# A change to a kernel

A Trainium2 kernel in Tile. Each change is traced through the code before it is run; then its result is given, and at the end why.

## The inputs

From the reference program:

~~~python
D_MODEL = 1024
BATCH = 1
SEQ = 256
DEPTH = 2
CHUNK = 64
Q_BLOCK = 128
EPS = 1e-6
MAX_OFFSET = 4096
HG_HEADS = 4
HG_DK = 128
HG_DV = 128
HG_WIDTH = HG_HEADS * HG_DV
MLA_HEADS = 8
MLA_NOPE = 64
MLA_ROPE = 32
MLA_V = 64
MLA_Q_LORA = 384
MLA_KV_LORA = 256
MLA_DQK = MLA_NOPE + MLA_ROPE
MLA_WIDTH = MLA_HEADS * MLA_V
ROPE_BASE = 10000.0
N_EXPERTS = 16
N_GROUPS = 4
EXPERTS_PER_GROUP = N_EXPERTS // N_GROUPS
TOPK_GROUPS = 1
TOP_K = 2
D_EXPERT = 512
IN_SIZES = (HG_HEADS * HG_DK,
            HG_HEADS * HG_DK,
            HG_HEADS * HG_DV,
            HG_WIDTH,
            MLA_Q_LORA,
            MLA_KV_LORA,
            MLA_ROPE,
            2 * D_MODEL)
IN_COLS = int(sum(IN_SIZES))
IN_SPLITS = tuple(int(v) for v in np.cumsum(IN_SIZES)[:-1])
kernel_name = "hybrid_hgrn2_mla_grouped_moe_adaln"
_drawn_inputs = setup_inputs
def setup_inputs(seed: int = 0) -> dict:
    key = jax.random.key(seed)
    ks = jax.random.split(key, 24)
    f32 = jnp.float32
    D = D_MODEL
    def nrm(k, shape, scale):
        return jax.random.normal(k, shape, f32) * scale
    positions = (jax.random.randint(ks[2], (BATCH, 1), 0, MAX_OFFSET, dtype=jnp.int32)
                 + jnp.arange(SEQ, dtype=jnp.int32)[None, :]).astype(jnp.int32)
    return {
        "x": nrm(ks[0], (BATCH, SEQ, D), 1.0),
        "c": nrm(ks[1], (BATCH, D), 1.0),
        "positions": positions,
        "ada_w": nrm(ks[3], (DEPTH, D, 6 * D), 0.5 * D ** -0.5),
        "ada_b": nrm(ks[4], (DEPTH, 6 * D), 0.02),
        "norm1_g": 1.0 + nrm(ks[5], (DEPTH, D), 0.02),
        "w_in": nrm(ks[6], (DEPTH, D, IN_COLS), D ** -0.5),
        "hg_lb_logits": nrm(ks[7], (DEPTH, HG_HEADS * HG_DK), 1.0),
        "hg_norm_g": 1.0 + nrm(ks[8], (DEPTH, HG_WIDTH), 0.02),
        "q_norm_g": 1.0 + nrm(ks[9], (DEPTH, MLA_Q_LORA), 0.02),
        "w_q_up": nrm(ks[10], (DEPTH, MLA_Q_LORA, MLA_HEADS * MLA_DQK), MLA_Q_LORA ** -0.5),
        "kv_norm_g": 1.0 + nrm(ks[11], (DEPTH, MLA_KV_LORA), 0.02),
        "w_kv_up": nrm(ks[12], (DEPTH, MLA_KV_LORA, MLA_HEADS * (MLA_NOPE + MLA_V)), MLA_KV_LORA ** -0.5),
        "w_br_a": nrm(ks[13], (DEPTH, HG_WIDTH, D), HG_WIDTH ** -0.5),
        "w_br_b": nrm(ks[14], (DEPTH, MLA_WIDTH, D), MLA_WIDTH ** -0.5),
        "w_out": nrm(ks[15], (DEPTH, D, D), D ** -0.5),
        "norm2_g": 1.0 + nrm(ks[16], (DEPTH, D), 0.02),
        "w_router": nrm(ks[17], (D, N_EXPERTS), D ** -0.5),
        "router_bias": nrm(ks[18], (N_EXPERTS,), 0.01),
        "w_gate": nrm(ks[19], (DEPTH, N_EXPERTS, D, D_EXPERT), D ** -0.5),
        "w_up": nrm(ks[20], (DEPTH, N_EXPERTS, D, D_EXPERT), D ** -0.5),
        "w_down": nrm(ks[21], (DEPTH, N_EXPERTS, D_EXPERT, D), D_EXPERT ** -0.5),
        "final_g": 1.0 + nrm(ks[22], (D,), 0.02),
    }
def setup_inputs(seed=0):
    import zlib
    import numpy as np
    out = dict(_drawn_inputs(seed))
    spreads = {}
    factors = {'norm1_g': 4.41,
     'hg_lb_logits': 3.821,
     'hg_norm_g': 3.752,
     'q_norm_g': 4.211,
     'kv_norm_g': 6.71,
     'final_g': 8.104,
     'norm2_g': 2.849}
    for name, (base, spread) in spreads.items():
        noise = np.random.default_rng([zlib.crc32(name.encode()), seed]).standard_normal(out[name].shape)
        drawn = base * np.exp(spread * noise) if base else spread * noise
        out[name] = __import__('jax').numpy.asarray(drawn.astype(out[name].dtype))
    for name, factor in factors.items():
        out[name] = (out[name] * factor).astype(out[name].dtype)
    return out
~~~

## The kernel

This version passes the check below. Parts that the changes do not touch are left out, as marked.

~~~python
from contextlib import ExitStack
import numpy as np
import concourse.bass as bass
import concourse.tile as tile
from concourse import mybir
from concourse._compat import with_exitstack
F32 = mybir.dt.float32
F32R = mybir.dt.float32r
U8 = mybir.dt.uint8
BF16 = mybir.dt.bfloat16
I32 = mybir.dt.int32
AF = mybir.ActivationFunctionType
ALU = mybir.AluOpType
AX = mybir.AxisListType
ENG = mybir.EngineType
P = 128
T = 256
NT = T // P
D = 1024
J = D // P
DEPTH = 2
EPS = 1e-6
HEADS = 4
LEVELS = (1, 2, 4, 8, 16, 32, 64)
MH = 8
NOPE = 64
ROPE = 32
DQK = NOPE + ROPE
MV = 64
QL = 384
KVL = 256
E = 16
NG = 4
CAP = 64
F = 512
FJ = F // P
IN_COLS = 4768
C_Q, C_F, C_V, C_HG, C_CQ, C_KV, C_KR, C_G = 0, 512, 1024, 1536, 2048, 2432, 2688, 2720
N_LAT = QL + KVL + ROPE
NW = 4
SEC = 8192
HALF = SEC // 2
QUART = SEC // 4
QD = D // 4
BIG = 1e30
MAGIC = 12582912.0
INV2PI = 0.15915494309189535
PI2_A, PI2_B, PI2_C = 6.28125, 0.0019350051879882812, 3.019916e-07
PI_F = 3.1415925
_VEC = [("ident", P), ("iota", CAP), ("mb", 64), ("swap", P), ("inv", 1), ("sgn", 1), ("four", 1), ("lt4", 16),
# ... lines 51 to 53 left out
_AT = {}
for _n, _w in _VEC:
    _AT[_n] = (sum(w for m, w in _VEC[:len(_AT)]), _w)
N_VEC = sum(w for _, w in _VEC)
N_MSK = P * (len(LEVELS) + 2)
SECTIONS = ("qf", "vg", "ga", "gb", "br", "out")
def _constants():
# ... lines 61 to 63 left out
    c["iota"] = np.tile(1 + np.arange(CAP), (P, 1))
# ... lines 65 to 72 left out
    c["lt4"] = np.tile((k[None, :] < k[:, None]).reshape(1, 16), (P, 1))
# ... lines 74 to 79 left out
def _rows(w, lead=0):
    *a, r, n = w.shape
    k = r // P
    w = w.reshape(*a, k, P, n)
    return np.moveaxis(w, -2, -3)
def _lay_out(v):
    parts, msk = _constants()
    def cols(a):
        a = a.reshape(-1, P)
        return a.T
# ... lines 90 to 98 left out
    def pick(*spans):
        return np.concatenate([w_in[..., a:b] for a, b in spans], axis=-1)
# ... lines 101 to 117 left out
    xT = np.moveaxis(v["x"][0].reshape(T, J, P), 0, 2).transpose(1, 0, 2)
# ... lines 119 to 122 left out
def _ap(t, dims):
    return bass.AP(tensor=t.tensor, offset=t.offset, ap=[t.ap[0]] + [list(d) for d in dims])
@with_exitstack
def trunk(ctx: ExitStack, tc: tile.TileContext, x, pos, vec_in, msk_in, lat_in, wb, wq_in, wkv_in, ada_in, we,
          out, stop=None):
    nc = tc.nc
    pe, ve, ac, gp = nc.tensor, nc.vector, nc.scalar, nc.gpsimd
    one = ctx.enter_context(tc.tile_pool(name="one", bufs=1))
    wk = ctx.enter_context(tc.tile_pool(name="wk", bufs=1))
    ps = ctx.enter_context(tc.tile_pool(name="ps", bufs=8, space=bass.MemoryType.PSUM))
    uid = [0]
    def nm(s):
        uid[0] += 1
        return f"{s}_{uid[0]}"
    def bank():
        return ps.tile([P, 512], F32, tag="bank", name=nm("bank"))
    def t2(name, shape=None, dt=F32):
        return wk.tile(shape or [P, 2, T], dt, tag="t2", bufs=6, name=nm(name))
    def solo(tag, shape, dt=F32):
        return wk.tile(shape, dt, tag=tag, bufs=1, name=nm(tag))
    def mm(o, l, r, start, stop):
        pe.matmul(o, l, r, start=start, stop=stop)
    size = {t: HALF for t in ("A0", "A1", "B0", "B1", "C0", "C1", "x0", "x1")}
    size.update(r0=QUART, r1=QUART, vm=QUART // 2, attn=QUART // 2)
    free = set(size) - {"vm", "attn"}
    blocked = {"B1", "C0", "C1", "x0", "x1"}
    held = {}
    def fetch(key, tag, src, at=0, cuts=1):
        assert tag in free, (key, tag)
        free.discard(tag)
        n = src.shape[-1]
        t = wk.tile([P, size[tag]], F32, tag=tag, bufs=1, name=nm("_".join(map(str, key)) + tag))
        o = t if len(src.shape) == 2 else t.rearrange("p (q n) -> p q n", n=n)
        for c in range(cuts):
            c = slice(c * n // cuts, (c + 1) * n // cuts)
            nc.sync.dma_start(o[..., c], src[..., c])
        held.setdefault(key, []).append((at, t, tag))
    vec = one.tile([P, N_VEC], F32, name="vec")
    nc.sync.dma_start(vec, vec_in)
    def v_(name, i=0, n=None):
        o, w = _AT[name]
        return vec[:, o + i:o + (i + n if n else w)]
    xT = one.tile([P, J, T], F32, name="xT")
    for j in range(0, J, 4):
        ac.dma_start(xT[:, j:j + 4, :], x[:, j:j + 4, :])
    posi = solo("vm", [P, T], I32)
    ac.dma_start(posi, bass.AP(tensor=pos.tensor, offset=pos.offset, ap=[[0, P], [1, T]]))
    msk = one.tile([P, len(LEVELS) + 1, P], U8, name="msk")
    ident, swap = v_("ident"), v_("swap")
    first = [(1, wk.tile([P, HALF], F32, tag="C0", bufs=1, name="sc1a"), 0),
             (1, wk.tile([P, HALF], F32, tag="C1", bufs=1, name="sc1b"), 2),
             (0, wk.tile([P, HALF], F32, tag="x0", bufs=1, name="sh1a"), 0),
             (0, wk.tile([P, HALF], F32, tag="x1", bufs=1, name="sh1b"), 2)]
    for i, t, q in first:
        nc.sync.dma_start(t.rearrange("p (q n) -> p q n", q=2), ada_in[0, i, q:q + 2].rearrange("q p n -> p q n"))
    ada_at = {0: [(0, 2), (0, 3), (0, 4), (0, 5), (1, 0), (1, 1)], 1: [(1, 2), (1, 3), (1, 4), (1, 5)]}
    todo, atodo, layer = [], [], [-1]
    for l in range(DEPTH):
        todo.append([("sec", l, n, h) for n in ("lat",) + SECTIONS for h in range(2)])
        todo.append([("moe", l, p, i, h) for p in range(E // 2) for i in range(3) for h in range(2)
                     if (p, i, h) != (0, 0, 0)])
    def issue():
        while todo and not todo[0]:
            todo.pop(0)
        for n, part in enumerate(todo[:2]):
            while part:
                key = part[0]
                if key[0] == "sec":
                    tags = ("A0", "A1", "B0") if key[2] in ("lat", "qf") else ("A0", "A1")
                elif key[1] > layer[0] or n and todo[0] and (todo[0][0][0] == "moe" or todo[0][0][2] in ("lat", "qf")):
                    break
                else:
                    tags = ("B0", "B1", "C0", "C1", "x0", "x1") + (() if n and todo[0] else ("A0", "A1"))
                s = [t for t in tags if t in free and t not in blocked]
                if not s:
                    break
                part.pop(0)
                if key[0] == "sec":
                    _, l, name, h = key
                    fetch(key, s[0], lat_in[l, h] if name == "lat" else wb[l, SECTIONS.index(name), h])
                else:
                    _, l, p, i, h = key
                    fetch(key[:4], s[0], we[l, p, i][:, h * HALF:(h + 1) * HALF], h * HALF,
                          cuts=2 if p == E // 2 - 1 else 1)
            if part and part[0][0] == "moe":
                break
        while atodo:
            key = atodo[0]
            tags = ("r0", "r1") if len(atodo) % 2 else ("B1",)
            if not free.issuperset(tags):
                break
            for n, t in enumerate(tags):
# ... lines 215 to 217 left out
    def early(l):
        at = 0
        for t in ("vm", "attn", "r1"):
            free.add(t)
            fetch(("moe", l, 0, 0), t, we[l, 0, 0][:, at:at + size[t]], at)
            at += size[t]
    def take(*key):
        return held[key][0][1]
    def done(*key):
        free.update(tag for _, _, tag in held.pop(key))
        issue()
    def spent(l, p, i, upto):
        keep = []
        for at, t, tag in held["moe", l, p, i]:
            if at + t.shape[1] <= upto:
                free.add(tag)
            else:
                keep.append((at, t, tag))
        held["moe", l, p, i] = keep
        issue()
    def own(*tags):
        for t in tags:
            assert t in free, t
            blocked.add(t)
    def disown(*tags):
        blocked.difference_update(tags)
        issue()
    def section(l, name):
        def cols(k, c):
            w = take("sec", l, name, c // 512).rearrange("p (k n) -> p k n", k=J)
            return w[:, k:k + 4, c % 512:c % 512 + P]
        return cols
    def expert(l, p, i, j, q, c0):
        n = F if i < 2 else D
        o = (2 * j + q) * n + c0
        at, t, _ = max((x for x in held["moe", l, p, i] if x[0] <= o), key=lambda x: x[0])
        return t[:, o - at:o - at + 512]
    ones = one.tile([P, P], F32, name="ones")
    gp.memset(ones, 1.0)
    epsb = one.tile([P, 1], F32, name="epsb")
    gp.memset(epsb, EPS)
    onesb = one.tile([P, P], BF16, name="onesb")
    gp.memset(onesb, 1.0)
    ca = one.tile([P, J], F32, name="ca")
    ac.activation(ca, v_("c"), AF.Silu)
    mod = [one.tile([P, 6, J], F32, name=f"mod{l}") for l in range(DEPTH)]
    def ada_sum(l, s, q, w, part):
        b = bank()
        for j in range(J):
            g = 32 * (j % 4)
            pe.matmul(b[g:g + 32, :QD], ca[:, j:j + 1].to_broadcast([P, 32]), w[:, j * QD:(j + 1) * QD],
                      start=j < 4, stop=j >= 4, tile_position=(0, g))
        ac.copy(part, b[:, :QD])
        return l, s, q, part, v_("four")
    def ada_finish(l, s, q, part, col):
        b = bank()
        for j in range(2):
            mm(b[:, j:j + 1], part[:, j * P:(j + 1) * P], col, True, True)
        ve.tensor_add(mod[l][:, s, 2 * q:2 * q + 2], b[:, :2], v_("adab", (l * 6 + s) * J + 2 * q, 2))
    def ada_steps(sections, cycle):
        last = []
        for l, s, q in ((*a, q) for a in sections for q in (0, 2)):
            we, wo = (t[:, i * QUART:(i + 1) * QUART] for _, t, g in held["ada", l, s, q]
                      for i in range(t.shape[1] // QUART))
            acc = wk.tile([P, 2, QD], F32, tag="acc", bufs=2, name=nm("acc"))
            wj = we.rearrange("p (j n) -> p j n", j=J)
            gp.tensor_tensor(wj, wj, ca.unsqueeze(2).to_broadcast([P, J, QD]), ALU.mult)
            for k in (4, 2, 1):
                k *= QD
                gp.tensor_tensor(we[:, :k] if k > QD else acc[:, 0], we[:, :k], we[:, k:2 * k], ALU.add)
            yield
            for j in range(J):
                wj, cj, a = wo[:, j * QD:(j + 1) * QD], ca[:, j:j + 1], acc[:, 1]
                if j:
                    ve.scalar_tensor_tensor(a, wj, cj, a, op0=ALU.mult, op1=ALU.add)
                else:
                    ve.tensor_scalar(a, wj, cj, None, op0=ALU.mult)
                if j % 2:
                    yield
            for a in last:
                ada_finish(*a)
            last = [(l, s, q + i, acc[:, i], ones[:, 0:1]) for i in range(2)]
            for _ in range(cycle - 5):
                yield
            done("ada", l, s, q)
        for a in last:
            ada_finish(*a)
    def warm(col, func=AF.Sqrt):
        w = wk.tile([P, 1], F32, tag="warm", bufs=2, name=nm("warm"))
        ac.activation(w, col, func, bias=epsb, scale=0.0)
    def rstd_x(src):
        b = bank()
        s = t2("sq")
        ac.activation(s, src[:, 0:2, :], AF.Square)
        for q in range(1, 4):
            sq = t2("sq")
            ac.activation(sq, src[:, 2 * q:2 * q + 2, :], AF.Square)
            ve.tensor_add(s, s, sq)
        for j in range(2):
            mm(b[:, :T], ones, s[:, j, :], j == 0, j == 1)
        r = t2("rstd", [P, T])
        ac.activation(r, b[:, :T], AF.Sqrt, bias=epsb, scale=1.0 / D)
        ve.reciprocal(r, r)
        return r
    def split(hi, lo, src, eng=ve):
        ac.copy(hi, src)
        eng.tensor_tensor(lo, src, hi, ALU.subtract)
    def modulated(src, g, sc, sh, put):
        a = wk.tile([P, J], F32, tag="acol", bufs=2, name=nm("acol"))
        ve.scalar_tensor_tensor(a, sc, 1.0, g, op0=ALU.add, op1=ALU.mult)
        r = rstd_x(src)
        for j in range(0, J, 2):
            h = put(j)
            ve.tensor_mul(h, src[:, j:j + 2, :], r.unsqueeze(1).to_broadcast([P, 2, T]))
            for i in range(2):
                ac.activation(h[:, i, :], h[:, i, :], AF.Identity, bias=sh[:, j + i:j + i + 1],
                              scale=a[:, j + i:j + i + 1])
            put(j, h)
    for i, t, q in first:
        for c in range(t.shape[1] // QUART):
            part = wk.tile([P, QD], F32, tag="acc", bufs=2, name=nm("part"))
            ada_finish(*ada_sum(0, i, q + c, t[:, c * QUART:(c + 1) * QUART], part))
    lb = one.tile([P, 2, HEADS], F32, name="lb")
    oml = one.tile([P, 2, HEADS], F32, name="oml")
    tri = one.tile([P, P], BF16, name="tri")
    cosT = one.tile([P, T], F32, name="cosT")
    sinT = one.tile([P, T], F32, name="sinT")
    def setup():
        lbt = t2("lbt", [P, 4, HEADS])
        lbe, lbm, lbs = lbt[:, 0:2], lbt[:, 2], lbt[:, 3]
        lg = v_("lbl").rearrange("p (l h) -> p l h", l=2)
        ve.tensor_max(lbm, lg[:, 0], lg[:, 1])
        for l in range(2):
            ve.tensor_sub(lbe[:, l], lg[:, l], lbm)
        ac.activation(lbe, lbe, AF.Exp)
        ve.tensor_add(lbs, lbe[:, 0], lbe[:, 1])
        ve.reciprocal(lbs, lbs)
        for l in range(2):
            ve.tensor_mul(lbe[:, l], lbe[:, l], lbs)
        ve.tensor_sub(lb[:, 0], lbe[:, 0], lbe[:, 0])
        ve.tensor_add(lb[:, 1], lbe[:, 0], lbe[:, 1])
        ve.tensor_sub(lb[:, 1], lb[:, 1], lbe[:, 0])
        ve.tensor_scalar(oml, lb, -1.0, 1.0, op0=ALU.mult, op1=ALU.add)
        ang = t2("ang", [P, T])
        turns = t2("turns", [P, T])
        ve.tensor_copy(ang, posi)
        ve.tensor_scalar(ang, ang, v_("inv"), None, op0=ALU.mult)
        for o, off, add in ((cosT, 0.25, 1.5707963267948966), (sinT, 0.0, 0.0)):
            ve.tensor_scalar(turns, ang, INV2PI, off, op0=ALU.mult, op1=ALU.add)
            ve.tensor_scalar(turns, turns, MAGIC, None, op0=ALU.add)
            ve.tensor_scalar(turns, turns, MAGIC, None, op0=ALU.subtract)
            ve.scalar_tensor_tensor(o, turns, -PI2_A, ang, op0=ALU.mult, op1=ALU.add)
            ve.scalar_tensor_tensor(o, turns, -PI2_B, o, op0=ALU.mult, op1=ALU.add)
            ve.scalar_tensor_tensor(o, turns, -PI2_C, o, op0=ALU.mult, op1=ALU.add)
            if add:
                ve.tensor_scalar(o, o, add, None, op0=ALU.add)
            ve.tensor_scalar(o, o, PI_F, -PI_F, op0=ALU.min, op1=ALU.max)
            ac.activation(o, o, AF.Sin)
        ve.tensor_scalar(sinT, sinT, v_("sgn"), None, op0=ALU.mult)
        trif, mskf = t2("trif", [P, P]), solo("vm", [P, len(LEVELS) + 1, P])
        nc.sync.dma_start(trif, msk_in[:, N_MSK - P:])
        nc.sync.dma_start(mskf, msk_in[:, :N_MSK - P].rearrange("p (n t) -> p n t", t=P))
        gp.tensor_copy(tri, trif)
        gp.tensor_copy(msk, mskf)
    def mixer(l, after):
        own("B1", "C0", "C1", "x0", "x1")
        layer[0] = l
        atodo.extend(("ada", *a, q) for a in ada_at[l] for q in (0, 2))
        issue()
        wq, wqr = solo("o9", [P, 3, MH * NOPE]), solo("attn", [P, 3, MH * ROPE])
        n = 3 * MH * NOPE
        nc.sync.dma_start(wq, wq_in[l, :, :n].rearrange("p (k n) -> p k n", k=3))
        nc.sync.dma_start(wqr, wq_in[l, :, n:].rearrange("p (k n) -> p k n", k=3))
        HG, GQ = (wk.tile([P, HALF], F32, tag=t, bufs=1, name=nm(t)) for t in ("C0", "C1"))
        fT, qs, hg, vh = (HG[:, i * 1024:(i + 1) * 1024].rearrange("p (h t) -> p h t", h=HEADS) for i in range(4))
        vhv = HG[:, 3072:4096].rearrange("p (t n) -> p t n", t=NT)
        ga = GQ[:, 0:2048].rearrange("p (j t) -> p j t", j=J)
        wkv = GQ[:, 0:2048].rearrange("p (k n) -> p k n", k=2)
        QK = GQ[:, 2048:4096].rearrange("p (a h t) -> p a h t", a=2, h=HEADS)
        nc.sync.dma_start(wkv, wkv_in[l].rearrange("p (k n) -> p k n", k=2))
        sh1, sc1, g1 = (mod[l][:, s, :] for s in (0, 1, 2))
        hh = solo("hA", [P, J, T], F32R)
        hl = solo("hB", [P, J, T], F32R)
        def put_h(j, h=None):
            if h is None:
                return t2("h")
            split(hh[:, j:j + 2, :], hl[:, j:j + 2, :], h)
        modulated(xT, v_("n1g", l * J, J), sc1, sh1, put_h)
        aside = [ada_steps(ada_at[l], 7 if l == 0 else 11)]
        def tick():
            for g in list(aside):
                if next(g, aside) is aside:
                    aside.remove(g)
        W = solo("x1", [P, NW, 2, 4, P], F32R)
        unit = [0]
        def wunit(src):
            u = unit[0] % NW
            unit[0] += 1
            v = [W[:, u, i] for i in range(2)]
            if src.shape[1] < 4:
                v = [a.rearrange("p k n -> p (k n)").rearrange("p (k n) -> p k n", k=2) for a in v]
            if len(src.shape) == 4:
                split(*(a.rearrange("p k (d n) -> p k d n", d=4) for a in v), src)
            else:
                split(*v, src)
            tick()
            return v
        def product(w, x, k0, o, first, last):
            wh, wl = w
            for k in range(4):
                for q, (a, b) in enumerate(((wh, x[0]), (wh, x[1]), (wl, x[0]))):
                    pe.matmul(o, a[:, k, :], b[:, k0 + k, :], start=first and k == 0 and q == 0,
                              stop=last and k == 3 and q == 2)
        def dense(w, c0, x, o, ks=(0, 4), kx=0):
            for n, k in enumerate(ks):
                product(wunit(w(k, c0)), x, k - kx, o, n == 0, n == len(ks) - 1)
        def pair(w, c0, x, **kw):
            b = bank()
            for i in range(2):
                dense(w, c0 + i * P, x, b[:, i * T:(i + 1) * T], **kw)
            return b
        def gemm(lhs, rhs, n, o):
            for k in range(n):
                mm(o, lhs(k), rhs(k), k == 0, k == n - 1)
        hx = (hh, hl)
        k0 = QL + KVL
        cq = HG[:, 3072:3840].rearrange("p (b t) -> p b t", b=3)
# ... lines 445 to 447 left out
        for k in (0, 4):
            w = take("sec", l, "lat", k // 4)[:, :4 * N_LAT].rearrange("p (k n) -> p k n", k=4)
            for i in range(6):
                if i < 5:
                    src = w[:, :, i * P:(i + 1) * P]
                else:
                    src = w[:, :, k0:k0 + ROPE].unsqueeze(2).to_broadcast([P, 4, 4, ROPE])
                product(wunit(src), hx, k, bs[i][:, :T], k == 0, k == 4)
            done("sec", l, "lat", k // 4)
        if l == 0:
            setup()
        for i in range(5):
            ac.copy(lat[i], bs[i][:, :T])
        kr = t2("kr")
        ac.copy(kr[:, 0, :], bs[5][:, :T])
        b = bank()
        mm(b[:, :T], swap, kr[:, 0, :], True, True)
        rows = slice(64, 96)
        ve.tensor_mul(kr[rows, 1, :], kr[rows, 0, :], cosT[rows])
        ve.tensor_mul(kr[rows, 0, :], b[rows, :T], sinT[rows])
        ve.tensor_add(kr[rows, 0, :], kr[rows, 0, :], kr[rows, 1, :])
        qkT = solo("x0", [P, 2, MH, T])
        qT, kT = qkT[:, 0], qkT[:, 1]
        ac.copy(kT[rows], kr[rows, 0, :].unsqueeze(1).to_broadcast([32, MH, T]))
        w = section(l, "qf")
        for i in range(2):
            b = pair(w, 256 * i, hx)
            ac.activation(fT[:, 2 * i:2 * i + 2, :], b, AF.Sigmoid)
        done("sec", l, "qf", 0)
        for h in range(HEADS):
            ve.tensor_scalar(fT[:, h, :], fT[:, h, :], oml[:, l, h:h + 1], lb[:, l, h:h + 1],
                             op0=ALU.mult, op1=ALU.add)
        b = bank()
        for i in range(5):
            if i in (0, 2, 3):
                sq = t2("lsq")
                n = 1 if i == 2 else 2
                ac.activation(sq[:, :n, :], ckv if i == 3 else cq[:, i:i + n, :], AF.Square)
            mm(b[:, :T] if i < 3 else b[:, T:], ones, sq[:, i % 2 if i < 3 else i - 3, :],
               i in (0, 3), i in (2, 4))
        r = t2("lr")
        ac.activation(r[:, 0, :], b[:, :T], AF.Sqrt, bias=epsb, scale=1.0 / QL)
        ac.activation(r[:, 1, :], b[:, T:], AF.Sqrt, bias=epsb, scale=1.0 / KVL)
        ve.reciprocal(r, r)
        for i in range(5):
            gcol = v_("qng", 3 * l + i, 1) if i < 3 else v_("kvng", 2 * l + i - 3, 1)
            ve.scalar_tensor_tensor(lat[i], lat[i], gcol, r[:, i // 3, :],
                                    op0=ALU.mult, op1=ALU.mult)
# ... lines 496 to 515 left out
        def up(wt, xs, dst):
            for i in range(2):
                b = bank()
                for h in range(2):
                    n = 2 * i + h
                    gemm(lambda k: wt[:, k, n * P:(n + 1) * P], lambda k: xs[k], len(xs), b[:, h * T:(h + 1) * T])
                for q in range(2):
                    ac.copy(dst[0:64, 4 * i + q:4 * i + q + 3:2, :],
                            b[64 * q:64 * q + 64, :].rearrange("p (h t) -> p h t", h=2))
# ... lines 525 to 531 left out
        attn = solo("attn", [P, NT, HEADS, P])
# ... lines 533 to 536 left out
        def level_products(n):
            src = [QK[:, 0], QK[:, 1]] if n >= 0 else [qs, QK[:, 1]]
            for t in range(NT):
                b = bank()
                for h in range(HEADS):
                    mm(b[:, h * P:(h + 1) * P], src[1][:, h, t * P:(t + 1) * P],
                       src[0][:, h, t * P:(t + 1) * P], True, True)
                ve.copy_predicated(attn[:, t], msk[:, n + 1, :].unsqueeze(1).to_broadcast([P, HEADS, P]),
                                   b.rearrange("p (h t) -> p h t", h=HEADS))
        def level_update(n):
            m = LEVELS[n]
            nb = HEADS * T // (2 * m)
            v = _ap(QK[:, 0], [[HEADS * T - m, 2], [2 * m, nb], [1, m]])
            v = bass.AP(tensor=v.tensor, offset=v.offset + m, ap=v.ap)
            f = _ap(tot[n], [[1, 2], [2, nb], [0, m]])
            ve.tensor_mul(v, v, f)
            if n < 6:
                ve.tensor_mul(tot[n + 1], tot[n][:, 0::2], tot[n][:, 1::2])
        ob = solo("o9", [P, 2, 4, T], F32R)
        scale = DQK ** -0.5
        def scores(t, hs):
# ... lines 558 to 564 left out
            mx = wk.tile([P, 4], F32, tag="mx", bufs=2, name=nm("mx"))
            sm = wk.tile([P, 4], F32, tag="sm", bufs=2, name=nm("sm"))
# ... lines 567 to 574 left out
            return p
        def attend(t, hs, p):
            nk = t + 1
            b = bank()
# ... lines 579 to 597 left out
        def gate(w, g, i):
            b = pair(w, 256 * i, hx)
            ac.activation(g[:, 2 * i:2 * i + 2, :], b, AF.Tanh, scale=0.5)
# ... lines 601 to 668 left out
        for sq in sqs:
# ... lines 670 to 717 left out
        hg1 = wk.tile([P, J], F32, tag="hg1", bufs=1, name=nm("hg1"))
        ve.tensor_scalar(hg1, g1, 0.5, None, op0=ALU.mult)
# ... lines 720 to 733 left out
    def moe(l):
        sh2, sc2, g2 = (mod[l][:, s, :] for s in (3, 4, 5))
        acol = wk.tile([P, J], F32, tag="acol", bufs=2, name=nm("acol"))
        ve.scalar_tensor_tensor(acol, sc2, 1.0, v_("n2g", l * J, J), op0=ALU.add, op1=ALU.mult)
        small = wk.tile([P, 512], F32, tag="acc", bufs=2, name=nm("small"))
        used = [0]
        def sm(shape, name, dt=F32):
            if dt != F32:
                return wk.tile(shape, dt, tag=name, bufs=1, name=nm(name))
            n = int(np.prod(shape[1:]))
            v = small[:, used[0]:used[0] + n]
            used[0] += n
            return v.rearrange("p (a b) -> p a b", b=shape[2]) if len(shape) == 3 else v
# ... lines 747 to 775 left out
        ac.activation(rt, rt, AF.Sqrt, bias=epsb, scale=1.0 / D)
        warm(rt[:, 0:1], AF.Sigmoid)
        ve.reciprocal(rt, rt)
        TE = [P, NT, E]
        TG = [P, NT, NG]
        sc = sm(TE, "sc")
# ... lines 782 to 784 left out
        hth, htl = solo("hB", [P, NT, J, P], F32R), solo("r0", [P, NT, J, P], F32R)
# ... lines 786 to 795 left out
        def ahead(v, n, o):
            sh = [P, n, 4, 4]
            vi, vj = v.unsqueeze(3).to_broadcast(sh), v.unsqueeze(2).to_broadcast(sh)
            gt, eq = (cmp[:, i, :16 * n].rearrange("p (n i j) -> p n i j", n=n, i=4) for i in range(2))
            ve.tensor_tensor(eq, vj, vi, ALU.is_equal)
            ve.tensor_tensor(gt, vj, vi, ALU.is_gt)
            ve.tensor_tensor(eq, eq, lt4.unsqueeze(1).to_broadcast(sh), ALU.mult)
            ve.tensor_add(gt, gt, eq)
            ve.tensor_reduce(o, gt, axis=AX.X, op=ALU.add)
# ... lines 805 to 808 left out
        ve.scalar_tensor_tensor(top, e4, 2.0, b4, op0=ALU.is_lt, op1=ALU.mult)
# ... lines 810 to 821 left out
        cw, left, den = sm(TE, "cw"), sm(TE, "left"), sm([P, NT], "den")
        rank = rk[:, :NT * E].rearrange("p (t e) -> p t e", t=NT)
        rq = sm(TE, "rq")
        ve.scalar_tensor_tensor(rq, rank, 1.0, selb, op0=ALU.add, op1=ALU.mult)
# ... lines 826 to 834 left out
        ve.tensor_reduce(den, cw, axis=AX.X, op=ALU.add)
        ve.reciprocal(den, den)
        ve.tensor_mul(cw, cw, den.unsqueeze(2).to_broadcast(TE))
        ve.scalar_tensor_tensor(left, rank, float(CAP), cw, op0=ALU.is_ge, op1=ALU.mult)
        cmax = sm([P, 1], "cmax")
        ve.tensor_reduce(cmax, rk[:, 2 * E:3 * E], axis=AX.X, op=ALU.max)
        cmaxi = sm([P, 1], "cmaxi", I32)
        ve.tensor_copy(cmaxi, cmax)
        sr = wk.tile([P, 512], F32R, tag="acc", bufs=2, name=nm("sr"))
# ... lines 844 to 851 left out
        def build_scatter(i):
            for t in range(NT):
                b = bank()
                for q in range(4):
                    mm(b[:, q * P:(q + 1) * P], oh[t][:, 4 * i + q, :], identr, True, True)
                ac.copy(St[i][:, :, t * P:(t + 1) * P], b.rearrange("p (q t) -> p q t", q=4))
        def weights(p):
            b = bank()
            for n in range(4):
                mm(b[:, :2], oh[n // 2][:, p, :], cws[:, n % 2, n // 2, 2 * p:2 * p + 2], n == 0, n == 3)
            for q in range(2):
                h = slice(64 * q, 64 * q + 64)
                ve.tensor_copy(wcol[h, p:p + 1], b[h, q:q + 1])
        def gather(p):
            for i in range(4):
                b = bank()
                for q in range(2):
                    j = 2 * i + q
                    bq = b[:, q * T:(q + 1) * T]
                    for n, x in enumerate((hth, hth, htl, htl)):
                        mm(bq, x[:, n % 2, j, :], oh[n % 2][:, p:p + 2, :].rearrange("p a s -> p (a s)"),
                           n == 0, n == 3)
                    o = xe[:, j].rearrange("p a s -> p (a s)")
                    if q:
                        ac.activation(o, bq, AF.Identity, bias=sh2[:, j:j + 1], scale=acol[:, j:j + 1])
                    else:
                        ve.tensor_scalar(o, bq, acol[:, j:j + 1], sh2[:, j:j + 1], op0=ALU.mult, op1=ALU.add)
        def pair_mm(x, i, p, halves=1):
            bs = [bank() for _ in range(halves)]
            k = FJ if i == 2 else J
            for j in range(k):
                for half, b in enumerate(bs):
                    for q in range(2):
                        pe.matmul(b[64 * q:64 * q + 64, :], x(j, q), expert(l, p, i, j, q, half * 512),
                                  start=(j == 0), stop=(j == k - 1), tile_position=(0, 64 * q))
                spent(l, p, i, (j + 1) * SEC // k)
            return bs
        def scatter(p):
            for i in range(4):
                b = bank()
                for q in range(2):
                    j = 2 * i + q
                    for n in range(2):
                        mm(b[:, q * T:(q + 1) * T], yv[:, n, j * P:(j + 1) * P], St[p // 4][:, p % 4, :],
                           n == 0, n == 1)
                for q in range(2):
                    j = 2 * i + q
                    ve.scalar_tensor_tensor(xT[:, j, :], b[:, q * T:(q + 1) * T], g2[:, j:j + 1],
                                            xT[:, j, :], op0=ALU.mult, op1=ALU.add)
        gather(0)
        for p in range(E // 2):
            xs = lambda j, q: xe[:, j, p % 2, 64 * q:64 * q + 64]
            bg, = pair_mm(xs, 0, p)
            he = t2("he", [P, FJ, P])
            sg = t2("sg", [P, FJ, P])
            ac.activation(sg, bg.rearrange("s (j f) -> s j f", j=FJ), AF.Silu)
# ... lines 908 to 915 left out
            for j in range(FJ):
                pe.transpose(b[:, j * P:(j + 1) * P], he[:, j, :], ident)
            heT = t2("heT", [P, FJ, P])
            ac.copy(heT, b.rearrange("p (j s) -> p j s", j=FJ))
            if p:
                scatter(p - 1)
            wc = wcol[:, p:p + 1]
            for half, b in enumerate(pair_mm(lambda j, q: heT[:, j, 64 * q:64 * q + 64], 2, p, 2)):
                c = slice(half * 512, (half + 1) * 512)
                ac.activation(yv[:, 0, c], b, AF.Copy, scale=wc)
                ve.scalar_tensor_tensor(yv[:, 1, c], b, wc, yv[:, 0, c], op0=ALU.mult, op1=ALU.subtract)
        scatter(E // 2 - 1)
        over = nc.values_load(cmaxi[0:1, 0:1], engines=[ENG.SP, ENG.Activation, ENG.DVE, ENG.PE, ENG.Pool],
                              min_val=0, max_val=T)
        with tc.If(over > CAP):
            hT, htok = solo("hA", [P, J, T]), solo("r1", [P, NT, J, P])
            ve.tensor_add(htok, hth, htl)
            for t in range(NT):
                for i in range(2):
                    b = bank()
                    for q in range(4):
                        pe.transpose(b[:, q * P:(q + 1) * P], htok[:, t, 4 * i + q, :], ident)
                    for q in range(4):
                        j = 4 * i + q
                        ve.tensor_scalar(hT[:, j, t * P:(t + 1) * P], b[:, q * P:(q + 1) * P], acol[:, j:j + 1],
                                         sh2[:, j:j + 1], op0=ALU.mult, op1=ALU.add)
            with tc.For_i(0, E // 2, 1) as p:
                for q in range(2):
                    spill(l, p, q, hT, left[:, :, q::2], g2)
        warm(cmax)
    def spill(l, p, q, hT, lefts, g2):
        lcol = t2("lcol", [P, NT, 1])
        ve.tensor_copy(lcol, lefts[:, :, bass.ds(p, 1)])
        ldiag = t2("ldiag", [P, NT, P])
        for t in range(NT):
            ve.tensor_scalar(ldiag[:, t, :], ident, lcol[:, t, :], None, op0=ALU.mult)
        b = bank()
        for t in range(NT):
            mm(b[:, t * P:(t + 1) * P], ones, ldiag[:, t, :], True, True)
        lrow = t2("lrow", [P, T])
        ve.tensor_copy(lrow, b[:, :T])
        for fb in range(FJ):
            gu = solo("o9", [P, 2, J, P])
            for i in range(2):
                nc.sync.dma_start(gu[:, i], we[l, bass.ds(p, 1), i].rearrange(
                    "o p (j q f) -> p (o j) q f", j=J, q=2)[:, :, q, fb * P:(fb + 1) * P])
            wd = solo("vm", [P, D])
            c0 = (2 * fb + q) * D
            nc.sync.dma_start(wd, we[l, bass.ds(p, 1), 2, :, c0:c0 + D].rearrange("o p d -> p (o d)"))
            b = bank()
            for i in range(2):
                for j in range(J):
                    mm(b[:, i * T:(i + 1) * T], gu[:, i, j, :], hT[:, j, :], j == 0, j == J - 1)
            hh = t2("hh", [P, T])
            ac.activation(hh, b[:, :T], AF.Silu)
            ve.tensor_mul(hh, hh, b[:, T:])
            ve.tensor_mul(hh, hh, lrow)
            for j in range(0, J, 2):
                b = bank()
                for i in range(2):
                    mm(b[:, i * T:(i + 1) * T], wd[:, (j + i) * P:(j + i + 1) * P], hh, True, True)
                for i in range(2):
                    ve.scalar_tensor_tensor(xT[:, j + i, :], b[:, i * T:(i + 1) * T], g2[:, j + i:j + i + 1],
                                            xT[:, j + i, :], op0=ALU.mult, op1=ALU.add)
    def final():
        o = solo("hA", [P, J, T])
        r = rstd_x(xT)
        for j in range(0, J, 2):
            for i in (j, j + 1):
                ve.scalar_tensor_tensor(o[:, i, :], xT[:, i, :], v_("fg", i, 1), r, op0=ALU.mult, op1=ALU.mult)
            if j % 4 == 2:
                nc.sync.dma_start(out[:, j - 2:j + 2, :], o[:, j - 2:j + 2, :])
    if stop == "pre":
        nc.sync.dma_start(out, xT)
        return
    for l in range(DEPTH):
        m = moe(l)
        mixer(l, m)
        if stop == f"mix{l}":
            nc.sync.dma_start(out, xT)
            return
        for _ in m:
            pass
        if stop == f"moe{l}":
            nc.sync.dma_start(out, xT)
            return
    final()
def kernel(**inputs):
    import concourse.bacc as bacc
    from concourse.bass_utils import run_bass_kernel_spmd
    nc = bacc.Bacc("TRN2", target_bir_lowering=False, num_devices=1)
    arrays, args = {}, []
    for name, a in _lay_out(inputs).items():
        arrays[f"in_{name}"] = a
        args.append(nc.dram_tensor(f"in_{name}", a.shape, mybir.dt.from_np(a.dtype), kind="ExternalInput").ap())
    out = nc.dram_tensor("out_x", (P, J, T), F32, kind="ExternalOutput").ap()
    with tile.TileContext(nc) as tc:
        trunk(tc, *args, out)
    r = run_bass_kernel_spmd(nc, [arrays], core_ids=[0])
    y = np.asarray(r.results[0]["out_x"])
    return np.ascontiguousarray(y.transpose(2, 1, 0).reshape(1, T, D))
~~~

## The check

Each version is built for the chip and then run in the instruction-level simulator with its race detector on. The run must end, and the outputs must be finite and agree with the reference within bounds. A version can fail by a data race, a semaphore race, a deadlock, NaN or inf, wrong values, a read of memory that it has not written, or a refusal by the build. The simulator fills memory that was never written with NaN and refuses most reads of bytes that still belong to an earlier tile. Tile gives a tile its slot at its first write; tiles of one tag take their slots in the order in which the code first writes them, while other ready work may be reordered; a deadlock over slots is found when the kernel is built.

## Change 1, to the kernel above

~~~diff
--- before.py
+++ after.py
@@ -163,10 +163,9 @@
         o, w = _AT[name]
         return vec[:, o + i:o + (i + n if n else w)]
     xT = one.tile([P, J, T], F32, name="xT")
-    for j in range(0, J, 4):
-        ac.dma_start(xT[:, j:j + 4, :], x[:, j:j + 4, :])
+    nc.sync.dma_start(xT, x)
     posi = solo("vm", [P, T], I32)
-    ac.dma_start(posi, bass.AP(tensor=pos.tensor, offset=pos.offset, ap=[[0, P], [1, T]]))
+    nc.sync.dma_start(posi, bass.AP(tensor=pos.tensor, offset=pos.offset, ap=[[0, P], [1, T]]))
     msk = one.tile([P, len(LEVELS) + 1, P], U8, name="msk")
     ident, swap = v_("ident"), v_("swap")
     first = [(1, wk.tile([P, HALF], F32, tag="C0", bufs=1, name="sc1a"), 0),
@@ -174,7 +173,10 @@
              (0, wk.tile([P, HALF], F32, tag="x0", bufs=1, name="sh1a"), 0),
              (0, wk.tile([P, HALF], F32, tag="x1", bufs=1, name="sh1b"), 2)]
     for i, t, q in first:
-        nc.sync.dma_start(t.rearrange("p (q n) -> p q n", q=2), ada_in[0, i, q:q + 2].rearrange("q p n -> p q n"))
+        cuts = 2 if (i, q) == (0, 2) else 1
+        for c in range(cuts):
+            o, n = t.rearrange("p (q n) -> p q n", q=2), 2 // cuts
+            nc.sync.dma_start(o[:, c:c + n], ada_in[0, i, q + c:q + c + n].rearrange("q p n -> p q n"))
     ada_at = {0: [(0, 2), (0, 3), (0, 4), (0, 5), (1, 0), (1, 1)], 1: [(1, 2), (1, 3), (1, 4), (1, 5)]}
     todo, atodo, layer = [], [], [-1]
     for l in range(DEPTH):
@@ -305,59 +307,32 @@
     def warm(col, func=AF.Sqrt):
         w = wk.tile([P, 1], F32, tag="warm", bufs=2, name=nm("warm"))
         ac.activation(w, col, func, bias=epsb, scale=0.0)
-    def rstd_x(src):
-        b = bank()
-        s = t2("sq")
-        ac.activation(s, src[:, 0:2, :], AF.Square)
-        for q in range(1, 4):
-            sq = t2("sq")
-            ac.activation(sq, src[:, 2 * q:2 * q + 2, :], AF.Square)
-            ve.tensor_add(s, s, sq)
-        for j in range(2):
-            mm(b[:, :T], ones, s[:, j, :], j == 0, j == 1)
+    def square_sum(b, q):
+        sq = t2("sq")
+        ac.activation(sq, xT[:, 2 * q:2 * q + 2, :], AF.Square)
+        for i in range(2):
+            mm(b[:, :T], ones, sq[:, i, :], q + i == 0, q + i == 4)
+    def rstd(b):
         r = t2("rstd", [P, T])
         ac.activation(r, b[:, :T], AF.Sqrt, bias=epsb, scale=1.0 / D)
         ve.reciprocal(r, r)
         return r
+    def normed(b):
+        r = rstd(b)
+        hs = []
+        for j in range(0, J, 2):
+            hs.append(t2("h"))
+            ve.tensor_mul(hs[-1], xT[:, j:j + 2, :], r.unsqueeze(1).to_broadcast([P, 2, T]))
+        return hs
     def split(hi, lo, src, eng=ve):
         ac.copy(hi, src)
         eng.tensor_tensor(lo, src, hi, ALU.subtract)
-    def modulated(src, g, sc, sh, put):
-        a = wk.tile([P, J], F32, tag="acol", bufs=2, name=nm("acol"))
-        ve.scalar_tensor_tensor(a, sc, 1.0, g, op0=ALU.add, op1=ALU.mult)
-        r = rstd_x(src)
-        for j in range(0, J, 2):
-            h = put(j)
-            ve.tensor_mul(h, src[:, j:j + 2, :], r.unsqueeze(1).to_broadcast([P, 2, T]))
-            for i in range(2):
-                ac.activation(h[:, i, :], h[:, i, :], AF.Identity, bias=sh[:, j + i:j + i + 1],
-                              scale=a[:, j + i:j + i + 1])
-            put(j, h)
-    for i, t, q in first:
-        for c in range(t.shape[1] // QUART):
-            part = wk.tile([P, QD], F32, tag="acc", bufs=2, name=nm("part"))
-            ada_finish(*ada_sum(0, i, q + c, t[:, c * QUART:(c + 1) * QUART], part))
     lb = one.tile([P, 2, HEADS], F32, name="lb")
     oml = one.tile([P, 2, HEADS], F32, name="oml")
     tri = one.tile([P, P], BF16, name="tri")
     cosT = one.tile([P, T], F32, name="cosT")
     sinT = one.tile([P, T], F32, name="sinT")
-    def setup():
-        lbt = t2("lbt", [P, 4, HEADS])
-        lbe, lbm, lbs = lbt[:, 0:2], lbt[:, 2], lbt[:, 3]
-        lg = v_("lbl").rearrange("p (l h) -> p l h", l=2)
-        ve.tensor_max(lbm, lg[:, 0], lg[:, 1])
-        for l in range(2):
-            ve.tensor_sub(lbe[:, l], lg[:, l], lbm)
-        ac.activation(lbe, lbe, AF.Exp)
-        ve.tensor_add(lbs, lbe[:, 0], lbe[:, 1])
-        ve.reciprocal(lbs, lbs)
-        for l in range(2):
-            ve.tensor_mul(lbe[:, l], lbe[:, l], lbs)
-        ve.tensor_sub(lb[:, 0], lbe[:, 0], lbe[:, 0])
-        ve.tensor_add(lb[:, 1], lbe[:, 0], lbe[:, 1])
-        ve.tensor_sub(lb[:, 1], lb[:, 1], lbe[:, 0])
-        ve.tensor_scalar(oml, lb, -1.0, 1.0, op0=ALU.mult, op1=ALU.add)
+    def tables():
         ang = t2("ang", [P, T])
         turns = t2("turns", [P, T])
         ve.tensor_copy(ang, posi)
@@ -374,12 +349,42 @@
             ve.tensor_scalar(o, o, PI_F, -PI_F, op0=ALU.min, op1=ALU.max)
             ac.activation(o, o, AF.Sin)
         ve.tensor_scalar(sinT, sinT, v_("sgn"), None, op0=ALU.mult)
+        lbt = t2("lbt", [P, 4, HEADS])
+        lbe, lbm, lbs = lbt[:, 0:2], lbt[:, 2], lbt[:, 3]
+        lg = v_("lbl").rearrange("p (l h) -> p l h", l=2)
+        ve.tensor_max(lbm, lg[:, 0], lg[:, 1])
+        for l in range(2):
+            ve.tensor_sub(lbe[:, l], lg[:, l], lbm)
+        ac.activation(lbe, lbe, AF.Exp)
+        ve.tensor_add(lbs, lbe[:, 0], lbe[:, 1])
+        ve.reciprocal(lbs, lbs)
+        for l in range(2):
+            ve.tensor_mul(lbe[:, l], lbe[:, l], lbs)
+        ve.tensor_sub(lb[:, 0], lbe[:, 0], lbe[:, 0])
+        ve.tensor_add(lb[:, 1], lbe[:, 0], lbe[:, 1])
+        ve.tensor_sub(lb[:, 1], lb[:, 1], lbe[:, 0])
+        ve.tensor_scalar(oml, lb, -1.0, 1.0, op0=ALU.mult, op1=ALU.add)
+    def masks():
         trif, mskf = t2("trif", [P, P]), solo("vm", [P, len(LEVELS) + 1, P])
         nc.sync.dma_start(trif, msk_in[:, N_MSK - P:])
         nc.sync.dma_start(mskf, msk_in[:, :N_MSK - P].rearrange("p (n t) -> p n t", t=P))
         gp.tensor_copy(tri, trif)
         gp.tensor_copy(msk, mskf)
-    def mixer(l, after):
+    tables()
+    b = bank()
+    for q in range(4):
+        square_sum(b, q)
+    hs0 = normed(b)
+    last = None
+    for i, t, q in first:
+        for c in range(2):
+            part = wk.tile([P, QD], F32, tag="acc", bufs=2, name=nm("part"))
+            part = ada_sum(0, i, q + c, t[:, c * QUART:(c + 1) * QUART], part)
+            if last:
+                ada_finish(*last)
+            last = part
+    ada_finish(*last)
+    def mixer(l, hs, after):
         own("B1", "C0", "C1", "x0", "x1")
         layer[0] = l
         atodo.extend(("ada", *a, q) for a in ada_at[l] for q in (0, 2))
@@ -398,11 +403,14 @@
         sh1, sc1, g1 = (mod[l][:, s, :] for s in (0, 1, 2))
         hh = solo("hA", [P, J, T], F32R)
         hl = solo("hB", [P, J, T], F32R)
-        def put_h(j, h=None):
-            if h is None:
-                return t2("h")
-            split(hh[:, j:j + 2, :], hl[:, j:j + 2, :], h)
-        modulated(xT, v_("n1g", l * J, J), sc1, sh1, put_h)
+        a = wk.tile([P, J], F32, tag="acol", bufs=2, name=nm("acol"))
+        ve.scalar_tensor_tensor(a, sc1, 1.0, v_("n1g", l * J, J), op0=ALU.add, op1=ALU.mult)
+        for j, h in zip(range(0, J, 2), hs):
+            for i in range(2):
+                k = j + i
+                ac.activation(hh[:, k, :], h[:, i, :], AF.Identity, bias=sh1[:, k:k + 1], scale=a[:, k:k + 1])
+                ve.tensor_scalar(h[:, i, :], h[:, i, :], a[:, k:k + 1], sh1[:, k:k + 1], op0=ALU.mult, op1=ALU.add)
+            ve.tensor_tensor(hl[:, j:j + 2, :], h, hh[:, j:j + 2, :], ALU.subtract)
         aside = [ada_steps(ada_at[l], 7 if l == 0 else 11)]
         def tick():
             for g in list(aside):
@@ -455,7 +463,7 @@
                 product(wunit(src), hx, k, bs[i][:, :T], k == 0, k == 4)
             done("sec", l, "lat", k // 4)
         if l == 0:
-            setup()
+            masks()
         for i in range(5):
             ac.copy(lat[i], bs[i][:, :T])
         kr = t2("kr")
@@ -886,7 +894,7 @@
                                   start=(j == 0), stop=(j == k - 1), tile_position=(0, 64 * q))
                 spent(l, p, i, (j + 1) * SEC // k)
             return bs
-        def scatter(p):
+        def scatter(p, total=None):
             for i in range(4):
                 b = bank()
                 for q in range(2):
@@ -898,6 +906,29 @@
                     j = 2 * i + q
                     ve.scalar_tensor_tensor(xT[:, j, :], b[:, q * T:(q + 1) * T], g2[:, j:j + 1],
                                             xT[:, j, :], op0=ALU.mult, op1=ALU.add)
+                if total is not None:
+                    square_sum(total, i)
+        def overflow():
+            over = nc.values_load(cmaxi[0:1, 0:1], engines=[ENG.SP, ENG.Activation, ENG.DVE, ENG.PE, ENG.Pool],
+                                  min_val=0, max_val=T)
+            room = [t for t in ("C0", "C1", "x0", "x1", "B1") if t in free][:2]
+            with tc.If(over > CAP):
+                both = solo(room[0], [P, 2, J * T])
+                hT = both[:, 0].rearrange("p (j t) -> p j t", j=J)
+                htok = both[:, 1].rearrange("p (t j d) -> p t j d", t=NT, j=J)
+                ve.tensor_add(htok, hth, htl)
+                for t in range(NT):
+                    for i in range(2):
+                        b = bank()
+                        for q in range(4):
+                            pe.transpose(b[:, q * P:(q + 1) * P], htok[:, t, 4 * i + q, :], ident)
+                        for q in range(4):
+                            j = 4 * i + q
+                            ve.tensor_scalar(hT[:, j, t * P:(t + 1) * P], b[:, q * P:(q + 1) * P],
+                                             acol[:, j:j + 1], sh2[:, j:j + 1], op0=ALU.mult, op1=ALU.add)
+                with tc.For_i(0, E // 2, 1) as p:
+                    for q in range(2):
+                        spill(l, p, q, hT, left[:, :, q::2], g2, room[1])
         gather(0)
         for p in range(E // 2):
             xs = lambda j, q: xe[:, j, p % 2, 64 * q:64 * q + 64]
@@ -919,31 +950,17 @@
             ac.copy(heT, b.rearrange("p (j s) -> p j s", j=FJ))
             if p:
                 scatter(p - 1)
+            if p == E // 2 - 1:
+                overflow()
+                warm(xT[:, 0, 0:1])
             wc = wcol[:, p:p + 1]
             for half, b in enumerate(pair_mm(lambda j, q: heT[:, j, 64 * q:64 * q + 64], 2, p, 2)):
                 c = slice(half * 512, (half + 1) * 512)
                 ac.activation(yv[:, 0, c], b, AF.Copy, scale=wc)
                 ve.scalar_tensor_tensor(yv[:, 1, c], b, wc, yv[:, 0, c], op0=ALU.mult, op1=ALU.subtract)
-        scatter(E // 2 - 1)
-        over = nc.values_load(cmaxi[0:1, 0:1], engines=[ENG.SP, ENG.Activation, ENG.DVE, ENG.PE, ENG.Pool],
-                              min_val=0, max_val=T)
-        with tc.If(over > CAP):
-            hT, htok = solo("hA", [P, J, T]), solo("r1", [P, NT, J, P])
-            ve.tensor_add(htok, hth, htl)
-            for t in range(NT):
-                for i in range(2):
-                    b = bank()
-                    for q in range(4):
-                        pe.transpose(b[:, q * P:(q + 1) * P], htok[:, t, 4 * i + q, :], ident)
-                    for q in range(4):
-                        j = 4 * i + q
-                        ve.tensor_scalar(hT[:, j, t * P:(t + 1) * P], b[:, q * P:(q + 1) * P], acol[:, j:j + 1],
-                                         sh2[:, j:j + 1], op0=ALU.mult, op1=ALU.add)
-            with tc.For_i(0, E // 2, 1) as p:
-                for q in range(2):
-                    spill(l, p, q, hT, left[:, :, q::2], g2)
-        warm(cmax)
-    def spill(l, p, q, hT, lefts, g2):
+        sums.append(bank())
+        scatter(E // 2 - 1, sums[-1])
+    def spill(l, p, q, hT, lefts, g2, room):
         lcol = t2("lcol", [P, NT, 1])
         ve.tensor_copy(lcol, lefts[:, :, bass.ds(p, 1)])
         ldiag = t2("ldiag", [P, NT, P])
@@ -955,11 +972,12 @@
         lrow = t2("lrow", [P, T])
         ve.tensor_copy(lrow, b[:, :T])
         for fb in range(FJ):
-            gu = solo("o9", [P, 2, J, P])
+            w = solo(room, [P, HALF])
+            gu = w[:, :2 * J * P].rearrange("p (i j f) -> p i j f", i=2, j=J)
             for i in range(2):
                 nc.sync.dma_start(gu[:, i], we[l, bass.ds(p, 1), i].rearrange(
                     "o p (j q f) -> p (o j) q f", j=J, q=2)[:, :, q, fb * P:(fb + 1) * P])
-            wd = solo("vm", [P, D])
+            wd = w[:, 2 * J * P:2 * J * P + D]
             c0 = (2 * fb + q) * D
             nc.sync.dma_start(wd, we[l, bass.ds(p, 1), 2, :, c0:c0 + D].rearrange("o p d -> p (o d)"))
             b = bank()
@@ -979,18 +997,19 @@
                                             xT[:, j + i, :], op0=ALU.mult, op1=ALU.add)
     def final():
         o = solo("hA", [P, J, T])
-        r = rstd_x(xT)
+        r = rstd(sums[-1])
         for j in range(0, J, 2):
             for i in (j, j + 1):
                 ve.scalar_tensor_tensor(o[:, i, :], xT[:, i, :], v_("fg", i, 1), r, op0=ALU.mult, op1=ALU.mult)
             if j % 4 == 2:
                 nc.sync.dma_start(out[:, j - 2:j + 2, :], o[:, j - 2:j + 2, :])
+    sums = []
     if stop == "pre":
         nc.sync.dma_start(out, xT)
         return
     for l in range(DEPTH):
         m = moe(l)
-        mixer(l, m)
+        mixer(l, normed(sums[-1]) if l else hs0, m)
         if stop == f"mix{l}":
             nc.sync.dma_start(out, xT)
             return
~~~

### Trace

1. Hunks in order.
- H1: `xT` loads in one SP DMA; `posi` moves to SP; the `x1` load (i=0, q=2) is cut in two.
- H2: `rstd_x` and `modulated` give way to `square_sum`, `rstd`, `normed` (tags `t2`, `bank`); `setup` splits into `tables` and `masks`.
- H3: `tables()`, the first sum of squares and `hs0` run before the mixer; `ada_finish` lags `ada_sum` by one (tag `acc`).
- H4: modulation writes `hh` (F32R) from ScalarE and `hl` from VectorE.
- H5: `masks()` replaces `setup()`.
- H6: `scatter` takes `total`; `overflow` uses two `room` tags.
- H7: `overflow` moves inside the last pair; `sums` gets a bank.
- H8: `spill` puts `gu` and `wd` in one `room` tile.
- H9: `final` and layer 1 read `sums[-1]`.

2. H1. With cuts=2, n=1: c=0 writes `o[:, 0:1]` from `ada_in[0,0,2:3]`, c=1 writes `o[:, 1:2]` from `3:4`. With cuts=1, n=2, c=0 the old slice is reproduced. Every byte of the four `first` tiles is written.

3. `square_sum` flags: `q + i == 0`, `q + i == 4`. The trips give q+i = 0,1; 1,2; 2,3; 3,4. Start falls only on (0,0), stop only on (3,1). The eight matmuls sum all J=8 rows into `b[:, :T]`, one group alone in its bank, and `rstd` keeps scale 1/D.

4. Tag `t2`, six slots, before layer 0. Allocations: `ang`, `turns`, `lbt`, four `sq`, `rstd`, four `h`. `tables` depends only on `posi` and `vec`, and each `sq` is freed by its two matmuls. Peak after that is `rstd` plus four `h`, five tiles. The `h` tiles are held until the modulation reads them, which needs `mod[0]` rows 0 and 1. `ada_sum` and `ada_finish` use `acc` and `bank`, not `t2`. For layer 1, `he`, `sg`, `heT` are dead after the last `pair_mm`, so the count is again five. No slot cycle forms.

5. Lagged `ada_finish`, `acc` with bufs=2. Trip 1 writes part 1; trip 2 writes part 2, then finishes 1; trip 3 needs part 1's slot, and its readers were issued in trip 2; trip 8 is followed by `ada_finish(*last)`. Two parts are live at most. Rebinding `part` to the returned tuple is harmless, since `ada_finish(*last)` unpacks five values. `range(2)` equals HALF//QUART = 4096/2048.

6. Tag `vm`. `posi` is read by `ve.tensor_copy(ang, posi)` in `tables`, earlier than before, so `mskf` finds the slot free in `masks`. `lb`, `oml`, `cosT`, `sinT` are written before their first mixer reads.

7. H4. `hh[:, k]` = Identity(h·a + sh1), stored as F32R. VectorE then overwrites `h[:, i]` with h·a + sh1, a write after ScalarE's read of the same tile that Tile tracks. `hl = h - hh`, so hh + hl is the VectorE value; the two engines differ by one rounding at most. Is an F32R output legal for `activation`? `ac.copy` into F32R is a copy on the same engine; on Identity with F32R the Trainium skill does not say. The dtype is four bytes in SBUF, and this stays a small open risk. The two pointer scalars of `tensor_scalar` are both F32. The two SBUF inputs `h` and `hh` both start at partition 0. `zip(range(0, 8, 2), hs)` pairs four with four.

8. `room`. Is the list two long at p=7, before the down matmul? `size` gives each half tag 4096 columns, and at p=7 each expert matrix takes two tags. At p=7, `pair_mm(xs, 0, 7)` has called `spent` up to 8192, freeing both gate halves; the up product stands in left-out lines 908 to 915. The down matrix holds two tags. Can `issue` refill the freed ones? For l=0, `todo[0]` is the mixer list of layer 1, whose `lat` and `qf` keys take only `A0`, `A1`, `B0`; the moe keys of layer 1 break on `key[1] > layer[0]`. `atodo` is extended only in `mixer`. Of five candidates the down matrix takes two, and up two more if not yet spent. For l=1 `todo` is empty. The `disown` calls and part of `issue` are left out. On the printed `pair_mm`, up is spent as well, so three or more are free.

9. Tiles in the `If`. `both` is [P, 2, 2048], 4096 columns, equal to the tag size. `hT` is `both[:, 0]`, `htok` is `both[:, 1]` with 2·8·128 = 2048 columns. `htok` is written by `tensor_add` before the transposes; all 2×2×4 blocks of `hT` are written before `spill`. In `spill`, `gu` takes columns 0 to 2047 and `wd` 2048 to 3071 of `w`, and only those are read. The earlier tiles of both room tags had their last readers issued before the `If`, which is what `free` records.

10. What is live across the `If`? Among others, `heT` (one `t2` slot), the down weights, `yv`, `wcol`, `St`, `small`; `hth` and `htl` are read inside it. Inside, `spill` holds `lcol`, `ldiag`, `lrow`, `hh`: one plus four is five, under six, and `lcol` and `ldiag` die early. No bank is open: `scatter(6)` has been evacuated and the transposed bank was copied to `heT`. The block no longer allocates `hA`, `r1`, `o9` or `vm`, tags that may still hold live data at this earlier point. The down DMAs were issued on SP ahead of `values_load`, into slots freed by earlier matmuls, so they do not wait on anything behind the block.

11. Does moving the spill change the values? It reads `hth`, `htl`, `left`, none derived from the updated `xT`, and adds `g2`·y into `xT`. The additions commute up to rounding. The spill precedes `scatter(7, total)`, so each `square_sum(total, i)` reads rows 2i and 2i+1 after their final update in the same trip i. The sums therefore include overflowed tokens.

12. `sums` bank. `sums.append` runs when the generator is driven, after `sums = []` exists. The bank is first written in trip 0 of the last scatter and stays open while trips 1 to 3 take three other banks; peak is well under eight. Other groups start in other banks, so its written bits are not cleared. It is read by `rstd(sums[-1])`, for layer 1 evaluated before `mixer` runs, when `sums` has one entry; `moe(1)` is a generator and has not started. `final` reads entry two.

13. `warm(xT[:, 0, 0:1])` reads written, finite data with scale 0.0, giving sqrt(EPS). It precedes the write of `xT[:, 0]` in the last scatter, ordered by Tile's tile history. The removed block's waits on `hA`, `r1`, `o9` and `vm` are ones that `final` and the next mixer still get through their own allocations of these tags.

14. Weighing. No printed line gives a certain fault. Possible ones rank as: a slot deadlock or refusal around the `If` now placed with `heT` and the down weights live; a short `room` list; the F32R Identity output. The riskiest new access is `solo(room[0], ...)` inside the `If`, closed by `if t in free`, which admits only tags whose readers are already issued. The forecast is a pass.

Verdict before the run: it passes the check (chance of passing: 66 in 100).

### Result

The version deadlocked.

~~~text
DeadlockException: Deadlock detected!
Tile ada_1_2_2r0_542_4420 (needed by I-4421, InstDMACopy from kernel.py::158) is waiting for a slot of tag 'r0' of pool 'wk' (bufs=1); all of that tag's slots are held by r0_280_2776.
Tile lcol_458_3954 (needed by I-3903, BassTileConditionalBlock from kernel.py::915) is waiting for a slot of tag 't2' of pool 'wk' (bufs=6); only 1 of that tag's slots is held (by heT_448_3859), but this control-flow block can't start until as many are free as its body uses.
Tile sec_1_lat_1A1_525_4346 (needed by I-4347, InstDMACopy from kernel.py::158) is waiting for a slot of tag 'A1' of pool 'wk' (bufs=1); all of that tag's slots are held by moe_0_7_2A1_430_3728.
Tile sec_1_qf_0A0_526_4356 (needed by I-4357, InstDMACopy from kernel.py::158) is waiting for a slot of tag 'A0' of pool 'wk' (bufs=1); all of that tag's slots are held by moe_0_7_2A0_431_3739.
Tile ada_1_2_2r1_543_4422 (needed by I-4423, InstDMACopy from kernel.py::158) is waiting for a slot of tag 'r1' of pool 'wk' (bufs=1); all of that tag's slots are held by r1_294_2836.
Tile attn_545_4425 (needed by I-4427, InstDMACopy from kernel.py::395) is waiting for a slot of tag 'attn' of pool 'wk' (bufs=1); all of that tag's slots are held by attn_292_2834.
Tile sec_1_qf_1B0_559_4559 (needed by I-4560, InstDMACopy from kernel.py::158) is waiting for a slot of tag 'B0' of pool 'wk' (bufs=1); all of that tag's slots are held by sec_1_lat_0B0_441_3803.
Tile moe_1_1_1x1_752_6775 (needed by I-6776, InstDMACopy from kernel.py::158) is waiting for a slot of tag 'x1' of pool 'wk' (bufs=1); all of that tag's slots are held by x1_551_4455.
Tile ada_1_4_0B1_608_5157 (needed by I-5158, InstDMACopy from kernel.py::158) is waiting for a slot of tag 'B1' of pool 'wk' (bufs=1); all of that tag's slots are held by ada_1_3_0B1_560_4633.
If the tiles on a line above must be live at the same time, raise bufs= for their tag or give some of them another tag.
[cut]
~~~

## Trying a fix

The `lcol_458_3954` line is the root: the conditional block needs more `t2` slots than are free, while only `heT_448_3859` holds one. Six minus one leaves five, so the body asks for all six. `spill` writes `lcol`, `ldiag`, `lrow` and four `hh`, and is traced twice: fourteen tiles over six slots. Change 1 moved `overflow()` between `ac.copy(heT, ...)` and the down `pair_mm`. `heT` is released only by that `pair_mm`, which cannot pass the block. The `A1` and `A0` lines, held by `moe_0_7_2A1` and `moe_0_7_2A0`, wait on the same matmuls; later lines belong to layer 1, and the message is cut. The block must stand where no `t2` tile is live, yet before the final sums: after the loop, ahead of the last `scatter`.

~~~diff
--- before.py
+++ after.py
@@ -951,7 +951,4 @@
             if p:
                 scatter(p - 1)
-            if p == E // 2 - 1:
-                overflow()
-                warm(xT[:, 0, 0:1])
             wc = wcol[:, p:p + 1]
             for half, b in enumerate(pair_mm(lambda j, q: heT[:, j, 64 * q:64 * q + 64], 2, p, 2)):
@@ -959,4 +956,6 @@
                 ac.activation(yv[:, 0, c], b, AF.Copy, scale=wc)
                 ve.scalar_tensor_tensor(yv[:, 1, c], b, wc, yv[:, 0, c], op0=ALU.mult, op1=ALU.subtract)
+        overflow()
+        warm(xT[:, 0, 0:1])
         sums.append(bank())
         scatter(E // 2 - 1, sums[-1])
~~~

After the last down `pair_mm`, `heT` and its weights are released, both output banks have been read into `yv`, and the `sums` bank is not yet written, so the block can get six `t2` slots and every bank. `room` can only gain candidates, and the squares still follow the spill. `yv` now crosses the block in a tag chosen in left-out lines, likely outside `room`. A second fault hidden in layer 1 or the unrun numerics is the main remaining risk. Chance of passing: 80 in 100.

The patched version passed the check.

The run confirms that the build schedules and the numbers hold with the block after the loop; the patched version was not run on a chip. It cures the fault. It gives up starting the block before the last down matmuls. The try says that the block must therefore stand "after the loop", which is too strong: with `heT` under its own tag, given room, no `t2` tile would be held at the old place either. That mend was not run. That `yv` lies outside `room` was a guess at left-out lines.

## Why change 1 failed

The rule comes from the message: where all the tiles of a tag that a control-flow block uses are allocated in its body, as the `t2` tiles are here, it starts only once as many slots of that tag are free as its body uses. A tile that is written before the block, whose slot the body needs and whose last reader cannot pass the block, therefore cannot be waited for. Before the change, the order of the code protected these lines: the block came after `scatter(E // 2 - 1)`, when every reader of `heT` had already been issued.

On a chip. The build stops while the instructions are being ordered, so no program exists and nothing reaches a chip.

The trace in hindsight. Step 10 went wrong: "one plus four is five, under six, and `lcol` and `ldiag` die early." It counted tiles live at once, assuming unchecked that a block takes slots one by one as straight-line code does. Step 14 ranked "a slot deadlock or refusal around the `If`" first, then closed it on the `room` tags alone.

Step 8's "Of five candidates the down matrix takes two" is false for layer 0: the message shows moe_0_7_2A0_431_3739 and moe_0_7_2A1_430_3728, on tags outside the five.

The other two risks, the `room` list and the F32R Identity output, remain in the patched version, the list now taken after the down weights are spent; neither fails the check.

To carry over. When a `tc.If` or `tc.For_i` block is moved between a tile's write and its last read, count every tile of that tag allocated in the body, not the peak live count. If the slots that the body uses, at most `bufs`, and the slots that such outside tiles hold, those that the body itself does not use, come together to more than `bufs`, and the last readers of those tiles cannot pass the block, the block cannot start. Here the body uses all six, so one outside tile is enough.
